# A change to a kernel

A Trainium2 kernel in raw Bass. Each change is traced through the code before it is run; then its result is given, and at the end why.

## The inputs

From the reference program:

~~~python
D_MODEL = 1024
BATCH = 1
SEQ = 256
DEPTH = 2
N_MIXERS = 2
SB_HEADS = 16
SB_HEAD_DIM = D_MODEL // SB_HEADS
Q_BLOCK = 128
D_RNN = (D_MODEL * 5) // 4
LRU_BLOCKS = 10
LRU_BLOCK_W = D_RNN // LRU_BLOCKS
CONV_W = 4
LRU_C = 8.0
D_FF = ((8 * D_MODEL // 3 + 127) // 128) * 128
N_SUB = 3
MACARON_W = 0.5
EPS = 1e-6
N_SB_LAYERS = (DEPTH + 1) // 2
N_LRU_LAYERS = DEPTH // 2
DEPTH_2 = 4
CHUNK = 64
N_MIXERS_2 = 3
MLA_HEADS = 16
QK_NOPE = 64
QK_ROPE = 32
V_HEAD = 64
Q_LORA = 384
KV_LORA = 256
ROPE_THETA = 10000.0
CONV_WIDTH = 31
POOL_WINDOWS = (2, 4, 8, 16)
POOL_GROUPS = len(POOL_WINDOWS)
D_FF_2 = 4 * D_MODEL
NORM_EPS = 1e-6
NEG_INF = -1e30
_first_inputs = second_inputs
_narrow_inputs = second_inputs
_drawn_inputs = setup_inputs
def setup_inputs(seed=0):
    out = dict(first_inputs(seed))
    for name, value in second_inputs(seed + 1).items():
        if name != "x":
            out[name + "_2"] = value
    return out
def setup_inputs(seed=0):
    import zlib
    import numpy as np
    out = dict(_drawn_inputs(seed))
    spreads = {}
    factors = {'lru_b_r': 4.537}
    for name, (base, spread) in spreads.items():
        noise = np.random.default_rng([zlib.crc32(name.encode()), seed]).standard_normal(out[name].shape)
        drawn = base * np.exp(spread * noise) if base else spread * noise
        out[name] = __import__('jax').numpy.asarray(drawn.astype(out[name].dtype))
    for name, factor in factors.items():
        out[name] = (out[name] * factor).astype(out[name].dtype)
    return out
~~~

## The kernel

This version passes the check below. Parts that the changes do not touch are left out, as marked.

~~~python
from contextlib import ExitStack
import numpy as np
import concourse.bass as bass
from concourse import mybir
F32 = mybir.dt.float32
F32R = mybir.dt.float32r
I32 = mybir.dt.int32
ALU = mybir.AluOpType
ACT = mybir.ActivationFunctionType
AX_X = mybir.AxisListType.X
P = 128
D = 1024
S = 256
KD = D // P
# ... lines 15 to 18 left out
HEADS, DH = 16, 64
NOPE, ROPE, VH = 64, 32, 64
QL, KVL = 384, 256
# ... lines 22 to 30 left out
PC = CH // 2
RAWS = 4
OPS = 4
# ... lines 34 to 43 left out
class Counts:
    def __init__(self):
        self.n = {}
    def get(self, what):
        return self.n.get(what, 0)
    def add(self, what, by):
        self.n[what] = self.get(what) + by
    def next(self, what):
        self.add(what, 1)
        return self.get(what) - 1
# ... lines 54 to 62 left out
def build(nc, t, out, stop=None):
# ... lines 64 to 66 left out
    def sem(name):
        return ctx.enter_context(nc.semaphore(name))
    with ctx:
        raw = sb("raw", [P, RAWS, CH])
        w_hi = sb("w_hi", [P, OPS, PC], F32R)
        w_lo = sb("w_lo", [P, OPS, PC], F32R)
# ... lines 73 to 75 left out
        tmp = sb("tmp", [P, KD, S])
        a_hi = sb("a_hi", [P, KD, S], F32R)
        a_lo = sb("a_lo", [P, KD, S], F32R)
        sig = sb("sig", [P, 2, 2, S])
        ev = sb("ev", [P, 2, 2, S])
        ones = sb("ones", [P, P])
        one1 = sb("one1", [P, P])
# ... lines 83 to 85 left out
        eps_col = sb("eps_col", [P, 1])
        lsp = sb("lsp", [P, 6, NB])
        rms = sb("rms", [P, 2, S])
        inv = sb("inv", [P, 2, S])
# ... lines 90 to 177 left out
        mod_used = sem("mod_used")
        turn_done = sem("turn_done")
# ... lines 180 to 185 stand in the diff
        xa_ready = sem("xa_ready")
        ahi_ready = sem("ahi_ready")
        ln_hi = sem("ln_hi")
        act_ready = sem("act_ready")
# ... lines 190 to 216 left out
        x_ready = sem("x_ready")
        tail_done = sem("tail_done")
        yg_ready = sem("yg_ready")
# ... lines 220 to 260 left out
        pool_step = sem("pool_step")
# ... lines 262 to 267 left out
        GROUPS = {"ffn1": 2, "sb": 1, "mla": 1, "ffn2": 1}
        stages, c, w, hid, grp = [], 0, 0, 0, 1
        for n, kind in enumerate(kinds):
            groups = list(range(grp, min(grp + GROUPS.get(kind, 0), len(kinds))))
# ... lines 272 to 274 left out
        if stop is not None:
            stages = stages[:stop]
        LAST_GROUP = max([0] + [h for z in stages for h in z["groups"]])
        st_pool = [z for z in stages if z["kind"] == "pool"]
        NPIECE = 2 * (stages[-1]["c"] + CHUNKS[stages[-1]["kind"]])
        act_base = [KD * (z["n"] + sum(y["kind"] == "conv" for y in stages[:z["n"]])) for z in stages]
        POST = ("mla", "ffn2", "conv", "pool")
# ... lines 282 to 287 stand in the diff
            return kinds[n - 1] not in ("ffn1", "lru")
        double = set()
        for st in stages:
# ... lines 291 to 334 left out
        def is_free(eng, w, i=0):
            eng.wait_ge(bank_free[w % 2], w // 2 + 1 + i)
# ... lines 337 to 340 left out
        def job_banks(w, n=4, width=S):
            return bk[:, 4 * (w % 2):4 * (w % 2) + n, 0:width]
        def job_flat(w, n):
            return bk[:, 4 * (w % 2):4 * (w % 2) + 4, :].rearrange("p b n -> p (b n)")[:, 0:n]
        block = ctx.enter_context(nc.Block())
        @block.sync
        def _(sp):
# ... lines 348 to 350 left out
            def plain(c, w, kt, n, col0, i=0):
# ... lines 352 to 438 left out
        def _(pool):
# ... lines 440 to 454 left out
            def mod_next(g, r):
                if r < KD:
                    mod_load(g, r)
                elif g < LAST_GROUP:
                    mod_load(g + 1, 0)
            def mod_rest(g, beside=None):
# ... lines 461 to 465 left out
                for b in range(2):
                    mod_next(g, 7 + b)
                    if beside is not None:
                        beside(3, b)
            def hid_low(n, pair, slot, width=2):
# ... lines 471 to 476 stand in the diff
            pool.affine_select(out=ident[:, :], in_=ident[:, :], compare_op=ALU.not_equal, fill=1.0, base=0,
                               pattern=[[-1, P]], channel_multiplier=1).then_inc(consts, 1)
            pool.memset(ones[:, :], 1.0 / D).then_inc(consts, 1)
            pool.memset(one1[:, :], 1.0)
# ... lines 481 to 487 left out
            pool.memset(rrow[:, 1, :], 1.0).then_inc(pool_step, 1)
            pool.wait_ge(pool_step, 2)
# ... lines 490 to 498 left out
            for st in stages:
                if st["kind"] in ("sb", "mla", "conv", "pool", "lru"):
                    is_done(pool, st["c"])
                if st["kind"] == "ffn2":
# ... lines 503 to 506 left out
                    with pool.Fori(0, 4) as i:
                        for b in range(2):
                            two_low(i, b)
# ... lines 510 to 526 stand in the diff
                        for tap in range(WIDTH):
# ... lines 528 to 533 stand in the diff
                    ins.then_inc(ph_zero, 1)
                    for q in range(4):
# ... lines 536 to 541 stand in the diff
                    for b in range(3):
# ... lines 543 to 550 stand in the diff
                    own_keys = sb_m[:, :].rearrange("p (b q) -> p b q", q=P)[:, 0:3:2, :]
                    pool.affine_select(out=own_keys, in_=own_keys, compare_op=ALU.is_gt, fill=HIDE, base=0,
# ... lines 553 to 558 stand in the diff
                        pool.wait_ge(ri_ready, n + 1)
                        pool.tensor_tensor(lri[:, n, 1, :], lri[:, n, 1, :], lxc[:, n, :], ALU.mult)\
                            .then_inc(ix_ready, 1)
                    for n in range(NB):
# ... lines 563 to 568 stand in the diff
            act.sem_inc(bank_free[0], 1)
            act.sem_inc(bank_free[1], 1)
            def pieces(a, b, i=0):
# ... lines 572 to 582 left out
            def squares(src, dst, n):
                for q in range(0, n, 2):
                    b = min(q + 2, n)
                    act.activation(dst[:, q:b, :], src[:, q:b, :], ACT.Square).then_inc(sq_ready, b - q)
            def x_squares(a, b, at, step=1):
                for j in range(a, b, step):
                    if at is not None:
                        act.wait_ge(x_ready, at + j + step)
                    act.activation(sq_pair(j // 2)[:, j % 2:j % 2 + step, :], x[:, j:j + step, :], ACT.Square)\
# ... lines 592 to 603 stand in the diff
                    if kind == "pool":
                        act.activation(ph[:, j, PADP:], tmp[:, j, :], ACT.Identity, bias=mv[:, g, j:j + 1]).then_inc(h_ready, 1)
                    else:
                        act.activation(a_hi[:, j, :], tmp[:, j, :], ACT.Identity, bias=mv[:, g, j:j + 1]).then_inc(ahi_ready, 1)
            def y_square(w, f, scale=None, bias=None):
                act.activation(sq_of(f), job_banks(w + f // 4)[:, f % 4, :], ACT.Square, bias=0.0 if bias is None else bias(f),
                               scale=1.0 if scale is None else scale(f)).then_inc(sq_ready, 1)
            def y_gated(g, w, f, scale=None, bias=None):
                act.activation(tmp[:, f, :], job_banks(w + f // 4)[:, f % 4, :], ACT.Identity, bias=0.0 if bias is None else bias(f),
                               scale=mv_g[:, g, f:f + 1] if scale is None else scale(f)).then_inc(yg_ready, 1)
            def y_first(g, w, c, b1=None, b2=None):
                is_done(act, c)
                act.wait_ge(mod_ready, g + 1)
                for f in range(4):
                    y_square(w, f, bias=b1)
                for f in range(4):
                    y_gated(g, w, f, bias=b2)
# ... lines 621 to 627 stand in the diff
                        act.wait_ge(tail_done, tail_base[g] + f - 3)
                    else:
                        is_done(act, c)
                for f, sq in ((4, 1), (4, 0), (5, 1), (5, 0), (6, 1), (7, 1), (6, 0), (7, 0)):
# ... lines 632 to 637 left out
                act.wait_ge(yg_ready, KD * (nt + 1))
                act.sem_inc(bank_free[(w + 1) % 2], 1)
            def heads_out(n, bank=4):
                if n >= 0 and n % 2 == 0 and n // 2 < HEADS // 2:
                    act.wait_ge(o_done, k.next("o") + 1)
                    act.activation(a_hi[:, n // 2, :], bk[:, bank + n // 2 % 2, 0:S], ACT.Copy).then_inc(ohi_ready, 1)
# ... lines 644 to 649 left out
            act.activation(lsp[:, 1, :], lsp[:, 0, :], ACT.Exp, scale=-1.0).then_inc(cact_ready, 1)
            pieces(0, 2)
            for st in stages:
# ... lines 653 to 673 left out
                if st["kind"] == "ffn2":
                    def relu(w, c, i, e):
                        is_done(act, c + 1 + e, i)
                        act.activation(sig[:, e, :, :], job_banks(w)[:, 2 * e:2 * e + 2, :], ACT.Relu).then_inc(sig_ready, 1)
# ... lines 678 to 693 left out
                elif st["kind"] == "mla":
                    nth = st["nth"]
# ... lines 696 to 710 stand in the diff
                    act.activation(unseen_r[:, :], unseen[:, :], ACT.Copy)
                    is_done(act, c + 4)
                    act.activation(sq_pair(1), job_banks(w + 1, 2), ACT.Square).then_inc(sq_ready, 2)
                    act.activation(sq_pair(2)[:, 0, :], job_banks(w + 1)[:, 2, :], ACT.Square).then_inc(sq_ready, 1)
                    act.activation(cn[:, 0:3, :], job_banks(w + 1, 3), ACT.Copy).then_inc(cq_out, 1)
# ... lines 716 to 722 stand in the diff
                        for e in range(2):
                            ins = act.activation(kf[0:NOPE, 8 * b + e:8 * b + 8:2, :],
                                                 job_banks(kv_job)[NOPE * e:NOPE * e + NOPE], ACT.Copy)
# ... lines 726 to 735 left out
                    for b in range(4):
                        is_done(act, c + 7 + b)
                        act.activation(qf[0:NOPE, 4 * b:4 * b + 4, :], job_banks(w + 6 + b)[0:NOPE], ACT.Copy)\
                            .then_inc(nope_out, 1)
# ... lines 740 to 746 stand in the diff
                            act.wait_ge(low_ready, m0 + m + 1)
                            if m >= 3:
                                act.wait_ge(pt_done, m0 + m - 2)
                            for n in (2 * m, 2 * m + 1):
                                for a in range(2):
                                    s = slice(P * a, P + 2 * P * a)
                                    ins = act.activation(two(mp, m)[:, n % 2, s], bk[:, 2 * (m % 2) + n % 2, s], ACT.Exp,
                                                         bias=low[:, n, a:a + 1], scale=scale,
# ... lines 755 to 768 left out
                elif st["kind"] == "conv":
                    for b in range(4):
                        pieces(p + 4 + 4 * b, p + 8 + 4 * b)
                        is_done(act, c + 1 + 2 * b)
                        for e in range(2):
                            ins = act.activation(sig[:, b % 2, e, :], job_banks(w + b)[:, e, :], ACT.Sigmoid,
                                                 bias=col("conv_b_pw1_2", KD + 2 * b + e))
                        ins.then_inc(csig_ready, 1)
                    def diagonals(n):
                        if n - CONV_DVE >= DIAGS:
                            act.wait_ge(dw_done, n - CONV_DVE - DIAGS + 1)
                        for tap in range(WIDTH):
                            ins = act.activation(diag[:, (n - CONV_DVE) % DIAGS, tap, :], ident[:, :], ACT.Copy,
                                                 scale=col("conv_w_dw_2", KD * tap + n))
                        ins.then_inc(diag_act, 1)
                    def filtered(n):
                        act.wait_ge(dw_done, n - CONV_DVE + 1)
                        act.activation(cacc[:, n, :], job_banks(w + 4)[:, n - CONV_DVE, :], ACT.Identity,
                                       bias=col("conv_b_dw_2", n)).then_inc(conv_act, 1)
# ... lines 788 to 794 stand in the diff
                    act.wait_ge(conv_act, KD - CONV_DVE)
                    act.sem_inc(bank_free[w % 2], 1)
# ... lines 797 to 802 left out
                    for j in range(KD):
                        act.wait_ge(ln_ready, j + 1)
                        act.activation(tmp[:, j, :], tmp[:, j, :], ACT.Silu, bias=col("conv_ln_b_2", j)).then_inc(silu_ready, 1)
                        act.wait_ge(silu_ready, j + 1)
                        act.activation(a_hi[:, j, :], tmp[:, j, :], ACT.Copy).then_inc(ln_hi, 1)
                    b1, b2 = lambda f: col("conv_b_pw2_2", f), lambda f: yb[:, 0, f:f + 1]
                    pieces(p + 20, p + 23)
                    act.wait_ge(yb_ready, 1)
                    y_first(g, w + 5, c + 10, b1, b2)
# ... lines 812 to 818 stand in the diff
                        for f in range(4 * m, 4 * m + 4):
                            act.wait_ge(pool_done, f + 1)
# ... lines 821 to 825 left out
                        act.wait_ge(yg_ready, KD * nt + 4 * m + 4)
                        act.sem_inc(bank_free[(w + m) % 2], 1)
                elif st["kind"] == "ffn1":
                    n = st["hid"]
                    def gated(w, slot, pair, i=0):
                        act.activation(sig[:, slot, :, :], job_banks(w, 2), ACT.Silu).then_inc(sig_ready, 1)
# ... lines 832 to 847 left out
                elif st["kind"] == "sb":
                    for b in range(4):
                        pieces(p + 4 + 4 * b, p + 8 + 4 * b)
                        is_done(act, c + 2 + 2 * b)
                        act.activation(qk[:, 4 * b:4 * b + 4, :], job_banks(w + b), ACT.Copy,
                                       scale=DH ** -0.5 if b < 2 else 1.0).then_inc(bank_free[(w + b) % 2], 1)
# ... lines 854 to 883 left out
                elif st["kind"] == "lru":
                    for b in range(5):
                        pieces(p + 4 + 4 * b, p + 8 + 4 * b)
                        is_done(act, c + 2 + 2 * b)
                        first = 4 * b
# ... lines 889 to 897 left out
                        for n in range(max(first - NB, 0), first + 4 - NB):
# ... lines 899 to 901 left out
                            act.activation(lxc[:, n, :], lxb[:, n, 0:S], ACT.Identity,
                                           bias=col("lru_conv_b", n), scale=col("lru_conv_w", n)).then_inc(xc_first, 1)
# ... lines 904 to 913 left out
                    for n in range(NB):
                        act.wait_ge(v_ready, n + 1)
                        act.activation(lri[:, n, 0, :], lri[:, n, 0, :], ACT.Sqrt).then_inc(s_ready, 1)
# ... lines 917 to 921 left out
        def _(pe):
            k = Counts()
            pe.sem_inc(piece_used, OPS)
            def piece(p, i, ready, xs, kt, outs, first, last):
                pe.wait_ge(lo_ready, 2 * RAWS + p + 1 + 8 * i)
                n = 2
                for r in range(n):
                    if ready is not None:
                        pe.wait_ge(*ready(kt + r))
                    wh, wl = (z[:, p % OPS, 512 * r:512 * r + 512] for z in (w_hi, w_lo))
                    xh, xl = (z(kt + r) for z in xs)
# ... lines 933 to 940 stand in the diff
                        pe.matmul(o, wh[:, s], xh, start=first, stop=False)
                        pe.matmul(o, wh[:, s], xl, start=False, stop=False)
                        ins = pe.matmul(o, wl[:, s], xh, start=False, stop=last)
                    return ins
                return go
# ... lines 946 to 955 left out
            def job(c, w, i, xs, kt0, kts, ready, outs=None, tail=None):
                is_free(pe, w, i)
                n = (kts + 1) // 2
                for q in range(n if tail is None else n - 1):
                    piece(2 * c + q, i, ready, xs, kt0 + 2 * q, outs or by_feature(w), q == 0, q == n - 1)
# ... lines 961 to 967 stand in the diff
                    for r in range(2):
                        wh, wl = (z[:, p % OPS, 512 * r + P * m:512 * r + P * m + P] for z in (w_hi, w_lo))
                        xh, xl = (z(kt + r) for z in xs)
                        pe.matmul(o, wh, xh, start=False, stop=False)
                        pe.matmul(o, wh, xl, start=False, stop=False)
                        ins = pe.matmul(o, wl, xh, start=False, stop=(r == 1))
                    if m < 3:
# ... lines 975 to 983 stand in the diff
                for j in range(a, b):
                    pe.wait_ge(sq_ready, k.next("sq") + 1)
                    ins = pe.matmul(job_flat(w, S), ones[:, :], sq_of(j), start=(j == 0), stop=(j == KD - 1))
# ... lines 987 to 992 stand in the diff
                    return
                is_free(pe, w)
                for q in range(2):
                    p = 2 * c + q
# ... lines 997 to 1002 stand in the diff
                            wh, wl = (z[:, (p + m // 2 * 2) % OPS, s:s + P] for z in (w_hi, w_lo))
                            pe.matmul(o, wh, a_hi[:, f, :], start=(f == 0), stop=False)
                            pe.matmul(o, wh, a_lo[:, f, :], start=False, stop=False)
                            ins = pe.matmul(o, wl, a_hi[:, f, :], start=False, stop=(f == KD - 1))
                    ins.then_inc(piece_used, 1 + 2 * q)
            def gate_up(c, w, i, second=None, act_from=None):
                is_free(pe, w, i)
                for q in range(4):
                    p = 2 * c + q
# ... lines 1012 to 1017 stand in the diff
                            o = job_banks(w)[:, q // 2 * 2 + m, :]
                            wh, wl = (z[:, p % OPS, 256 * r + P * m:256 * r + P * m + P] for z in (w_hi, w_lo))
                            pe.matmul(o, wh, a_hi[:, f, :], start=(f == 0), stop=False)
                            pe.matmul(o, wh, a_lo[:, f, :], start=False, stop=False)
# ... lines 1022 to 1025 left out
            def mean(w, src, n, ready=None):
                is_free(pe, w)
                for j in range(n):
                    if ready is not None:
                        ready(j)
                    else:
                        pe.wait_ge(sq_ready, k.next("sq") + 1)
                    ins = pe.matmul(job_flat(w, S), ones[:, :], src(j), start=(j == 0), stop=(j == n - 1))
                ins.then_inc(mean_done, 1)
# ... lines 1035 to 1037 left out
            def head_out(h, v, wt, ready, bank=4):
                m, r = h // 2, slice(DH * (h % 2), DH * (h % 2) + DH)
                pe.wait_ge(*ready)
                if h % 2 == 0 and m >= 2:
                    pe.wait_ge(oact_ready, k.get("oact") + m - 1)
# ... lines 1043 to 1066 left out
            def turned():
                pe.wait_ge(turn_read, k.get("turn"))
# ... lines 1069 to 1077 left out
            pe.matmul(bk[:, 1, 0:S], one1[0:1, :], pos_f[:, :], start=True, stop=True).then_inc(rope_in, 1)
# ... lines 1079 to 1081 left out
            for st in stages:
                c, w, g = st["c"], st["w"], st["n"]
                A = (y_hi, y_lo)
# ... lines 1085 to 1094 stand in the diff
                    gate_up(c + 2, w + 1, 0)
                    with pe.Fori(1, 4) as i:
                        for b in range(2):
# ... lines 1098 to 1100 left out
                elif st["kind"] == "mla":
                    C = (lambda f: cn_hi[:, f, :], lambda f: cn_lo[:, f, :])
                    nc_ = 3 * st["nth"]
                    def by_columns(w, starts):
                        def go(p, r, f, xs, first, last):
                            wh, wl = (z[:, p % OPS, :] for z in (w_hi, w_lo))
# ... lines 1107 to 1115 left out
                    def c_mean(bank, src):
                        for j, s in enumerate(src):
                            pe.wait_ge(sq_ready, k.next("sq") + 1)
                            ins = pe.matmul(bank, ones[:, :], s, start=(j == 0), stop=(j == len(src) - 1))
                        ins.then_inc(mean_done, 1)
                    for n, (width, starts) in enumerate(((KVL + 2 * ROPE, (0, P, KVL - NOPE)), (QL, (0, P, 2 * P)))):
                        is_free(pe, w + n)
                        go = by_columns(w + n, lambda r: [r * width + a for a in starts])
                        for q in range(4):
# ... lines 1125 to 1130 stand in the diff
                            ins.then_inc(piece_used, 1)
                            if n and q == 0:
                                c_mean(job_banks(w)[:, 3, :], [sq_pair(0)[:, j, :] for j in range(2)])
                        turned()
                    pe.wait_ge(cn_ready, nc_ + 1)
                    for b in range(2):
# ... lines 1137 to 1139 left out
                        for r in range(2):
                            pe.wait_ge(lo_ready, 2 * RAWS + p + r + 1)
                            wh, wl = (z[:, (p + r) % OPS, :] for z in (w_hi, w_lo))
# ... lines 1143 to 1152 left out
                        for a in range(2):
                            for r in range(2):
                                wh, wl = (z[:, (p + r) % OPS, 512:] for z in (w_hi, w_lo))
# ... lines 1156 to 1162 left out
                        pe.sem_inc(piece_used, 2)
# ... lines 1164 to 1245 left out
                elif st["kind"] == "pool":
                    pe.wait_ge(lo_ready, 2 * RAWS + 2 * c + 2)
                    for f in range(KD):
# ... lines 1249 to 1251 left out
                        if f % 2 == 0:
                            pe.wait_ge(act_ready, nq + f + 2)
                        o, s = job_banks(w + f // 4)[:, f % 4, :], slice(P * f, P * f + P)
                        for r in range(2):
                            wh, wl = (z[:, (2 * c + r) % OPS, s] for z in (w_hi, w_lo))
# ... lines 1257 to 1262 left out
                    pe.sem_inc(piece_used, 2)
                    y_mean(w + 2)
                elif st["kind"] == "ffn1":
# ... lines 1266 to 1271 left out
                    for b in range(8, 11):
                        gate_up(c + 2 * b, w + b, 0, second=(lambda: mod_sum(st["groups"][0], w + 9)) if b == 8 else None)
                        turned()
                    job(c + 22, w + 11, 0, H, 0, 22, lambda f: (hid_ready, 2 + st["hid"] + f // 2 + 1))
                    job(c + 28, w + 12, 0, H, 0, 22, None, tail=w + 13)
# ... lines 1277 to 1283 stand in the diff
                    is_read(pe, w + 4)
                    is_read(pe, w + 5)
# ... lines 1286 to 1310 left out
                    pe.wait_ge(oact_ready, HEADS // 2)
                    job(c + 12, w + 6, 0, A, 0, KD, None)
# ... lines 1313 to 1319 stand in the diff
                    pe.wait_ge(lw_landed, 32)
                    for n in range(NB):
# ... lines 1322 to 1330 left out
            pe.wait_ge(x_ready, x_count(LAST + 1))
# ... lines 1332 to 1337 left out
        def _(dve):
            k = Counts()
            dve.sem_inc(lo_ready, 2 * RAWS)
            dve.sem_inc(mod_used, 2)
            dve.sem_inc(hid_ready, 2)
            def own(ins):
                ins.then_inc(dve_step, 1)
                return k.next("step") + 1
            def own_wait(n):
                dve.wait_ge(dve_step, n)
# ... lines 1348 to 1357 left out
            def mod_add(g, r, h):
                cc = cact[:, 0:KD] if g < 6 else cact[:, KD:2 * KD]
                if g == 0:
                    u = 2 * r + h
                    src = first_mod[:, u % FIRSTS, :]
                    dve.wait_ge(first_landed[u % FIRSTS], 16 * (u // FIRSTS + 1))
                else:
                    src = mod_raw[:, h, :]
                    dve.wait_ge(mod_landed[h], 16 * (UNITS // 2 * (g - 1) + r + 1))
                dve.wait_ge(mod_used, UNITS * g + 2 * r + h + 1)
                a = mod_acc[:, h * MODW:(h + 1) * MODW]
                if isinstance(r, int) and r == 0:
                    dve.tensor_scalar(a, src, cc[:, 0:1], None, ALU.mult).then_inc(mod_used, 1)
                    return
                dve.scalar_tensor_tensor(out=a, in0=src, scalar=cc[:, bass.ds(r, 1)],
                                         in1=a, op0=ALU.mult, op1=ALU.add).then_inc(mod_used, 1)
            def turn_in(dst, w, n):
                dve.wait_ge(turn_done, k.next("turn") + 1)
                dve.tensor_copy(dst, job_flat(w, n)).then_inc(turn_read, 1)
            def mod_finish(g, w):
                dve.wait_ge(turn_done, k.next("turn") + 1)
                dve.tensor_tensor(mv[:, g, :], mod_out(w), mod_bias(g), ALU.add).then_inc(turn_read, 1)
                dve.wait_ge(turn_read, k.get("turn"))
# ... lines 1381 to 1386 left out
                elif g % 3 == 1:
                    ins = dve.tensor_scalar(mv_g[:, g, :], gate, 1.0, None, ALU.add)
                else:
                    ins = dve.tensor_scalar(mv_g[:, g, :], gate, 1.0, 0.5, ALU.add, ALU.mult)
                ins.then_inc(mod_ready, 1)
# ... lines 1392 to 1398 stand in the diff
                for j in range(KD):
                    dve.scalar_tensor_tensor(out=x[:, j, :], in0=x[:, j, :], scalar=col("final_norm_g", j),
                                             in1=iv, op0=ALU.mult, op1=ALU.mult).then_inc(x_ready, 1)
            def a_values(g, kind, p):
                iv = inverse()
                dve.wait_ge(mod_ready, g + 1)
                for j in range(KD + 2):
# ... lines 1406 to 1408 left out
                    if j >= 2 and kind != "pool":
                        f = j - 2
                        dve.wait_ge(ahi_ready, k.next("ahi") + 1)
                        dve.scalar_tensor_tensor(out=a_lo[:, f, :], in0=tmp[:, f, :], scalar=mv[:, g, f:f + 1],
                                                 in1=a_hi[:, f, :].bitcast(F32), op0=ALU.add, op1=ALU.subtract)\
                            .then_inc(act_ready, 1)
# ... lines 1415 to 1419 left out
            def post(p):
                if p is not None:
                    pieces(p + 2, p + 3)
# ... lines 1423 to 1430 stand in the diff
                    if q:
# ... lines 1432 to 1437 stand in the diff
                    dve.wait_ge(ohi_ready, k.next("ohi") + 1)
                    dve.tensor_tensor(a_lo[:, m, :], bk[:, bank + m % 2, 0:S], a_hi[:, m, :].bitcast(F32),
                                      ALU.subtract).then_inc(oact_ready, 1)
            def residual(w, c, m, g):
                for j in range(4):
# ... lines 1443 to 1447 left out
                    dve.scalar_tensor_tensor(out=x[:, f, :], in0=job_banks(w)[:, j, :],
                                             scalar=mv_g[:, g, f:f + 1], in1=x[:, f, :],
                                             op0=ALU.mult, op1=ALU.add).then_inc(x_ready, 1)
# ... lines 1451 to 1460 left out
            own_wait(own(dve.tensor_scalar(r, u, 2.0, None, ALU.add)))
            own_wait(own(dve.reciprocal(r2, r)))
            own_wait(own(dve.tensor_tensor(r, u, r2, ALU.mult)))
            own_wait(own(dve.tensor_tensor(r2, r, r, ALU.mult)))
            own_wait(own(dve.tensor_scalar(s, r2, 1.0 / 17, 1.0 / 15, ALU.mult, ALU.add)))
            for d in (13, 11, 9, 7, 5, 3, 1):
                own_wait(own(dve.tensor_tensor(s, s, r2, ALU.mult)))
                own_wait(own(dve.tensor_scalar(s, s, 1.0 / d, None, ALU.add)))
            own_wait(own(dve.scalar_tensor_tensor(out=s, in0=s, scalar=2.0, in1=r, op0=ALU.mult, op1=ALU.mult)))
            own_wait(own(dve.tensor_scalar(r, col("lru_lambda", 0, NB), -1.0, 0.0, ALU.mult, ALU.max)))
            own_wait(own(dve.tensor_tensor(s, s, r, ALU.add)))
# ... lines 1472 to 1474 left out
            own_wait(own(dve.tensor_copy(rcol[:, :], bk[:, 0, 0:2])))
# ... lines 1476 to 1478 left out
            own_wait(own(dve.tensor_scalar(turns_i[:, :], ang, 1.0 / (2 * np.pi), None, ALU.mult)))
            own_wait(own(dve.tensor_copy(tr, turns_i[:, :])))
            parts = two_pi_parts()
            for n, cst in enumerate(parts):
                own_wait(own(dve.scalar_tensor_tensor(out=red if n % 2 == 0 else ang, in0=tr, scalar=-cst,
# ... lines 1484 to 1493 left out
            for st in stages:
# ... lines 1495 to 1657 left out
                elif st["kind"] == "pool":
# ... lines 1659 to 1664 left out
                    for lv, win in enumerate(WINDOWS):
                        f = 2 * lv
                        if step is not None:
                            own_wait(step)
                        step = own(dve.tensor_tensor(dst[:, f:, win - 1:], src[:, f:, win - 1:],
                                                     src[:, f:, win - 1 - win // 2:PP - win // 2], ALU.add))
                        own_wait(step)
# ... lines 1672 to 1674 left out
                        own_wait(own(dve.tensor_tensor(pp[:, f:f + 2, 0:PADP], s[:, :, 0:PADP],
                                                       share[:, lv:lv + 1, :].to_broadcast([P, 2, PADP]), ALU.mult)))
                        own_wait(own(dve.tensor_tensor(pp[:, f:f + 2, 0:PADP], pp[:, f:f + 2, 0:PADP], h[:, :, 0:PADP],
                                                       ALU.subtract)))
                        dve.tensor_copy(a_hi[:, f:f + 2, :], pp[:, f:f + 2, :]).then_inc(pp_ready, 1)
                        src, dst = dst, (pb if dst is pa else pa)
                    post(None)
                elif st["kind"] == "ffn1":
# ... lines 1683 to 1698 left out
                    for b in range(8, 11):
# ... lines 1700 to 1702 left out
                        else:
                            mod_add(st["groups"][1], b - 9, 1)
                        pieces(p + 4 * b + 6, p + 4 * b + 8)
                        mod_add(st["groups"][1], b - 8, 0)
                        product(w + b, c + 2 * b + 2, b % 2, n + b)
# ... lines 1708 to 1714 stand in the diff
                        pieces(p + 4 + 2 * u, p + 6 + 2 * u)
                        mod_add(st["groups"][0], u // 2, u % 2)
                    pieces(p + 24, p + 28)
                    for m in range(HEADS // 2 + 3):
                        heads_out(2 * (m - 3), 6)
                        if m < HEADS // 2:
# ... lines 1721 to 1723 left out
                            dve.scalar_tensor_tensor(out=two(sb_s, m), in0=z_banks(m), scalar=0.0, in1=two(sb_l, m),
                                                     op0=ALU.max, op1=ALU.add).then_inc(sp_ready, 1)
# ... lines 1726 to 1732 left out
                elif st["kind"] == "lru":
                    pieces(p + 4, p + 24)
                    step = {}
                    for a in range(0, NB, 2):
                        for tap in range(1, TAPS):
                            for n in range(a, a + 2):
                                if tap == 1:
                                    dve.wait_ge(xc_first, n + 1)
                                else:
                                    own_wait(step[n])
# ... lines 1743 to 1752 left out
                    for n in range(NB):
                        own_wait(step[n])
                        dve.scalar_tensor_tensor(out=lri[:, n, 0, :], in0=lri[:, n, 0, :], scalar=1.0,
                                                 in1=lru_t(n), op0=ALU.add, op1=ALU.mult).then_inc(v_ready, 1)
# ... lines 1757 to 1797 left out
~~~

## The check

Each version is built for the chip and then run in the instruction-level simulator with its race detector on. The run must end, and the outputs must be finite and agree with the reference within bounds. A version can fail by a data race, a semaphore race, a deadlock, NaN or inf, wrong values, a read of memory that it has not written, or a refusal by the build. The simulator fills memory that was never written with NaN and refuses most reads of bytes that still belong to an earlier tile.

## Change 1, to the kernel above

~~~diff
--- before.py
+++ after.py
@@ -180,6 +180,9 @@
         turn_read = sem("turn_read")
         mod_ready = sem("mod_ready")
         sq_ready = sem("sq_ready")
+        four_ready = sem("four_ready")
+        log_ready = sem("log_ready")
+        far_ready = sem("far_ready")
         mean_done = sem("mean_done")
         rms_ready = sem("rms_ready")
         h_ready = sem("h_ready")
@@ -282,6 +285,16 @@
         def after(n):
             return "first" if n == 0 else "final" if n == 6 else "post" if kinds[n - 1] in POST else "plain"
         tail_base = [3 * sum(kd != "pool" for kd in kinds[:n]) for n in range(len(kinds))]
+        tail_squares, sq = [], 0
+        for z in stages:
+            sq += {"plain": 0}.get(after(z["n"]), KD) + {"mla": 5, "conv": KD}.get(z["kind"], 0)
+            tail_squares.append(sq)
+            sq += KD
+        roots_by, roots = [], 0
+        for z in stages:
+            roots += 1 + (after(z["n"]) == "final") + {"mla": 2, "conv": 1}.get(z["kind"], 0)
+            roots_by.append(roots + 1)
+            roots += z["kind"] in POST
         def x_count(n):
             return KD * (n + (n >= 6))
         def early(n):
@@ -471,6 +484,19 @@
                 pool.wait_ge(hhi_ready, n + 1)
                 pool.tensor_tensor(hid_lo[:, tiles(pair, width), :], ev[:, slot, :, :],
                                    hid_hi[:, tiles(pair, width), :].bitcast(F32), ALU.subtract).then_inc(hid_ready, 1)
+            def first_four(n):
+                pool.wait_ge(sq_ready, tail_squares[n] + 4)
+                pool.tensor_tensor(sig[:, 0, :, :], sig[:, 0, :, :], sig[:, 1, :, :], ALU.add).then_inc(pool_step, 1)
+                pool.wait_ge(pool_step, k.next("pstep") + 3)
+                pool.tensor_tensor(sig[:, 0, 0, :], sig[:, 0, 0, :], sig[:, 0, 1, :], ALU.add).then_inc(four_ready, 1)
+            def last_pair(n):
+                m = sum(z["kind"] in POST for z in stages[:n])
+                pool.wait_ge(rms_ready, roots_by[n])
+                pool.wait_ge(yg_ready, KD * m + KD)
+                pool.tensor_tensor(tmp[:, 6:8, :], tmp[:, 6:8, :], inv[:, (roots_by[n] - 1) % 2, :].unsqueeze(1).to_broadcast([P, 2, S]),
+                                   ALU.mult).then_inc(pool_step, 1)
+                pool.wait_ge(pool_step, k.next("pstep") + 3)
+                pool.tensor_tensor(x[:, 6:8, :], x[:, 6:8, :], tmp[:, 6:8, :], ALU.add).then_inc(far_ready, 1)
             pool.memset(eps_col[:, :], EPS)
             pool.memset(ident[:, :], 0.0).then_inc(pool_step, 1)
             pool.wait_ge(pool_step, 1)
@@ -510,17 +536,23 @@
                             if g and b == 1:
                                 mod_load(g[0], i + 1)
                     if g:
-                        for r in range(5, KD + 1):
+                        for r in range(5, KD):
                             mod_next(g[0], r)
+                    first_four(st["n"])
+                    if g:
+                        mod_next(g[0], KD)
+                    last_pair(st["n"])
                 elif st["kind"] == "mla":
                     pool.memset(unseen[:, :], 0.0).then_inc(pool_step, 1)
-                    pool.wait_ge(pool_step, 3 + k.next("pstep"))
+                    pool.wait_ge(pool_step, k.next("pstep") + 3)
                     pool.memset(unseen[:, 0:64], 1.0)
                     pool.memset(unseen[:, P + 64:2 * P], HIDE)
                     pool.memset(unseen[:, P + 320:P + 384], HIDE).then_inc(late_made, 1)
                     if st["groups"]:
                         for r in range(1, KD + 1):
                             mod_next(st["groups"][0], r)
+                    first_four(st["n"])
+                    last_pair(st["n"])
                 elif st["kind"] == "conv":
                     pool.memset(cu[:, :, 0:WIDTH - 1], 0.0).then_inc(cu_zero, 1)
                     for n in range(CONV_DVE, CONV_ACT):
@@ -528,6 +560,8 @@
                             ins = pool.tensor_scalar(diag[:, (n - CONV_DVE) % DIAGS, tap, :], ident[:, :],
                                                      col("conv_w_dw_2", KD * tap + n), None, ALU.mult)
                         ins.then_inc(diag_ready, 1)
+                    first_four(st["n"])
+                    last_pair(st["n"])
                 elif st["kind"] == "pool":
                     for buf in (ph, pa, pb):
                         ins = pool.memset(buf[:, :, 0:PADP], 0.0)
@@ -536,6 +570,7 @@
                         pool.wait_ge(pp_ready, q + 1)
                         pool.tensor_tensor(a_lo[:, 2 * q:2 * q + 2, :], pp[:, 2 * q:2 * q + 2, :],
                                            a_hi[:, 2 * q:2 * q + 2, :].bitcast(F32), ALU.subtract).then_inc(act_ready, 2)
+                    last_pair(st["n"])
                 elif st["kind"] == "ffn1":
                     g, n = st["groups"][0], st["hid"]
                     mod_rest(g, lambda i, b: hid_low(n + 2 * i + b, 2 * i + b, b))
@@ -543,8 +578,10 @@
                         if b:
                             mod_next(g + 1, b)
                         hid_low(n + 8 + b, 8 + b, b % 2)
-                    for r in range(3, KD + 1):
+                    for r in range(3, KD):
                         mod_next(g + 1, r)
+                    first_four(st["n"])
+                    mod_next(g + 1, KD)
                 elif st["kind"] == "sb":
                     pool.memset(sb_m[:, :], 0.0).then_inc(pool_step, 1)
                     pool.wait_ge(pool_step, 3 + k.next("pstep"))
@@ -553,6 +590,7 @@
                                        pattern=[[0, 2], [1, P]], channel_multiplier=-1).then_inc(later_made, 1)
                     for r in range(1, KD + 1):
                         mod_next(st["groups"][0], r)
+                    first_four(st["n"])
                 elif st["kind"] == "lru":
                     pool.memset(lxb[:, :, 0:TAPS - 1], 0.0).then_inc(xb_zero, 1)
                     for n in range(NB):
@@ -563,6 +601,7 @@
                         pool.wait_ge(y_ready, n + 1)
                         pool.tensor_tensor(y_lo(n), lg[:, n, :], y_hi(n).bitcast(F32),
                                            ALU.subtract).then_inc(lact_ready, 1)
+                    first_four(st["n"])
         @block.scalar
         def _(act):
             k = Counts()
@@ -592,12 +631,17 @@
                         .then_inc(sq_ready, step)
             def x_half(n, m, w):
                 if m:
-                    act.preload_act_table(ACT.Sqrt)
+                    act.preload_act_table_set("natural_log_exp_and_others")
                 x_squares(4 * m, 4 * m + 4, x_count(n))
                 act.sem_inc(bank_free[(w + m) % 2], 1)
+            def inverse_root(bank, scale):
+                act.wait_ge(mean_done, k.next("mean") + 1)
+                n = k.next("root")
+                act.activation(rms[:, n % 2, :], bank, ACT.Ln, bias=eps_col[:, 0:1], scale=scale).then_inc(log_ready, 1)
+                act.wait_ge(log_ready, n + 1)
+                act.activation(inv[:, n % 2, :], rms[:, n % 2, :], ACT.Exp, scale=-0.5).then_inc(rms_ready, 1)
             def root(w, scale=1.0):
-                act.wait_ge(mean_done, k.next("mean") + 1)
-                act.activation(rms[:, k.next("root") % 2, :], job_flat(w, S), ACT.Sqrt, bias=eps_col[:, 0:1], scale=scale).then_inc(rms_ready, 1)
+                inverse_root(job_flat(w, S), scale)
             def a_high(g, kind):
                 for j in range(KD):
                     act.wait_ge(xa_ready, KD * g + j + 1)
@@ -621,7 +665,7 @@
                 act.wait_ge(yg_ready, KD * k.get("tails") + 4)
                 act.sem_inc(bank_free[w % 2], 1)
             def y_tail(g, w, c, b1=None, b2=None):
-                act.preload_act_table(ACT.Sqrt)
+                act.preload_act_table_set("natural_log_exp_and_others")
                 nt = k.next("tails")
                 def tile(f):
                     if f < 7:
@@ -696,15 +740,11 @@
                     def c_high(a, b):
                         act.wait_ge(c_normed, k.next("cn") + 1)
                         act.activation(cn_hi[:, a:b, :], cn[:, a:b, :], ACT.Copy).then_inc(cnh_ready, 1)
-                    def c_root(bank, scale):
-                        act.wait_ge(mean_done, k.next("mean") + 1)
-                        act.activation(rms[:, k.next("root") % 2, :], bank, ACT.Sqrt, bias=eps_col[:, 0:1], scale=scale)\
-                            .then_inc(rms_ready, 1)
                     pieces(p + 4, p + 6)
                     is_done(act, c + 2)
                     act.activation(sq_pair(0), job_banks(w, 2), ACT.Square).then_inc(sq_ready, 2)
                     pieces(p + 6, p + 8)
-                    c_root(job_banks(w)[:, 3, :], D / KVL)
+                    inverse_root(job_banks(w)[:, 3, :], D / KVL)
                     pieces(p + 8, p + 10)
                     c_high(3, 5)
                     act.wait_ge(late_made, nth + 1)
@@ -716,7 +756,7 @@
                     act.wait_ge(cq_out, nth + 1)
                     act.sem_inc(bank_free[(w + 1) % 2], 1)
                     pieces(p + 10, p + 12)
-                    c_root(job_banks(w + 1)[:, 3, :], D / QL)
+                    inverse_root(job_banks(w + 1)[:, 3, :], D / QL)
                     for b in range(2):
                         kv_job = w + 2 + 2 * b
                         act.wait_ge(kv_done, 4 * nth + 2 * b + 1)
@@ -740,7 +780,7 @@
                         pieces(p + 16 + 2 * b, p + 18 + 2 * b)
                     scale = (NOPE + ROPE) ** -0.5
                     o0 = k.get("o")
-                    act.preload_act_table(ACT.Exp)
+                    act.preload_act_table_set("natural_log_exp_and_others")
                     m0 = HEADS // 2 * nth
                     for m in range(HEADS // 2 + 4):
                         if m < HEADS // 2:
@@ -788,7 +828,7 @@
                     diagonals(6)
                     filtered(4)
                     diagonals(7)
-                    act.preload_act_table(ACT.Sqrt)
+                    act.preload_act_table_set("natural_log_exp_and_others")
                     filtered(5)
                     filtered(6)
                     filtered(7)
@@ -812,7 +852,7 @@
                     pieces(p + 23, p + 27)
                     y_tail(g, w + 5, c + 12, b1, b2)
                 elif st["kind"] == "pool":
-                    act.preload_act_table(ACT.Sqrt)
+                    act.preload_act_table_set("natural_log_exp_and_others")
                     nt = k.next("tails")
                     act.wait_ge(yb_ready, 2)
                     for m in range(2):
@@ -933,8 +973,12 @@
                     f, l = first and r == 0, last and r == n - 1
                     ins = outs(wh, wl, xh, xl, f, l)
                 ins.then_inc(piece_used, 2 if p in double else 1)
-            def by_feature(w):
+            def by_feature(w, act_from=None):
                 def go(wh, wl, xh, xl, first, last):
+                    if first and act_from is not None:
+                        first_feature([(job_banks(w)[:, m, :], wh[:, P * m:P * m + P], wl[:, P * m:P * m + P])
+                                       for m in range(4)], act_from)
+                        return None
                     for m in range(4):
                         o = job_banks(w)[:, m, :]
                         s = slice(P * m, P * m + P)
@@ -961,7 +1005,10 @@
                 if tail is not None:
                     last_piece(2 * c + n - 1, w, xs, kt0 + 2 * n - 2, tail)
             def last_piece(p, w, xs, kt, tail):
-                sums(tail, 0, 4)
+                is_free(pe, tail)
+                pe.wait_ge(four_ready, k.next("tail") + 1)
+                pe.matmul(job_flat(tail, S), ones[:, :], sig[:, 0, 0, :], start=True, stop=False)
+                k.add("sq", 4)
                 pe.wait_ge(lo_ready, 2 * RAWS + p + 1)
                 for m in range(4):
                     o = job_banks(w)[:, m, :]
@@ -975,9 +1022,10 @@
                         ins.then_inc(tail_done, 1)
                     else:
                         ins.then_inc(piece_used, 2 if p in double else 1)
-                    if m == 2:
-                        sums(tail, 4, 5)
-                sums(tail, 5, KD)
+                sums(tail, 4, KD)
+            def keep_busy(bank, n):
+                for _ in range(n):
+                    pe.matmul(bank[:, 0:P], one1[:, :], one1[:, :], start=True, stop=True)
             def sums(w, a, b):
                 if a == 0:
                     is_free(pe, w)
@@ -987,6 +1035,14 @@
                 if b == KD:
                     ins.then_inc(mean_done, 1)
                     k.add("root", 1)
+            def first_feature(outs, act_from):
+                pe.wait_ge(ahi_ready, KD * k.next("ahi") + 1)
+                for o, wh, wl in outs:
+                    pe.matmul(o, wh, a_hi[:, 0, :], start=True, stop=False)
+                    pe.matmul(o, wl, a_hi[:, 0, :], start=False, stop=False)
+                pe.wait_ge(act_ready, act_from + 1)
+                for o, wh, wl in outs:
+                    pe.matmul(o, wh, a_lo[:, 0, :], start=False, stop=False)
             def first_gate_up(c, w, act_from, early):
                 if not early:
                     gate_up(c, w, 0, act_from=act_from)
@@ -997,6 +1053,10 @@
                     pe.wait_ge(lo_ready, 2 * RAWS + p + 3)
                     for r in range(4):
                         f = 4 * q + r
+                        if f == 0:
+                            first_feature([(job_banks(w)[:, m, :], *(z[:, (p + m // 2 * 2) % OPS, P * (m % 2):P * (m % 2) + P]
+                                                                     for z in (w_hi, w_lo))) for m in range(4)], act_from)
+                            continue
                         pe.wait_ge(act_ready, act_from + f + 1)
                         for m in range(4):
                             o, s = job_banks(w)[:, m, :], 256 * r + P * (m % 2)
@@ -1012,6 +1072,10 @@
                     pe.wait_ge(lo_ready, 2 * RAWS + p + 1 + 8 * i)
                     for r in range(4):
                         f = q % 2 * 4 + r
+                        if act_from is not None and q == 0 and f == 0:
+                            first_feature([(job_banks(w)[:, m, :], *(z[:, p % OPS, P * m:P * m + P] for z in (w_hi, w_lo)))
+                                           for m in range(2)], act_from)
+                            continue
                         if act_from is not None and q < 2:
                             pe.wait_ge(act_ready, act_from + f + 1)
                         for m in range(2):
@@ -1085,10 +1149,14 @@
                 H = (lambda f: hid_hi[:, f, :], lambda f: hid_lo[:, f, :])
                 if st["late"]:
                     mod_sum(st["late"], w + 1)
+                if after(g) == "post":
+                    keep_busy(job_banks(w)[:, 3, :], 12)
                 if after(g) != "plain":
                     sums(w, 0, KD)
+                    keep_busy(job_banks(w)[:, 3, :], 8)
                 nq = act_base[g]
                 act_in = lambda f: (act_ready, nq + f + 1)
+                first_in = lambda f: act_in(f) if f else (ahi_ready, KD * k.get("ahi") + 1)
                 if st["kind"] == "ffn2":
                     first_gate_up(c, w, nq, early(g))
                     turned()
@@ -1125,6 +1193,10 @@
                             p = 2 * (c + 2 * n) + q
                             pe.wait_ge(lo_ready, 2 * RAWS + p + 1)
                             for r in range(2):
+                                if n == 0 and q + r == 0:
+                                    first_feature([(job_banks(w)[:, m, :], w_hi[:, p % OPS, a:a + P], w_lo[:, p % OPS, a:a + P])
+                                                   for m, a in enumerate(starts)], nq)
+                                    continue
                                 if n == 0:
                                     pe.wait_ge(*act_in(2 * q + r))
                                 ins = go(p, r, 2 * q + r, A, q == 0 and r == 0, q == 3 and r == 1)
@@ -1277,7 +1349,8 @@
                 elif st["kind"] == "sb":
                     for i in range(2):
                         for b in range(2):
-                            job(c + 2 * b, w + b, i, A, 0, KD, act_in if i + b == 0 else None)
+                            job(c + 2 * b, w + b, i, A, 0, KD, first_in if i + b == 0 else None,
+                                by_feature(w, nq) if i + b == 0 else None)
                             turned()
                     for b in range(2):
                         job(c + 8 + 2 * b, w + 4 + b, 0, A, 0, KD, None, by_token(w + 4 + b))
@@ -1313,7 +1386,7 @@
                     job(c + 14, w + 7, 0, A, 0, KD, None, tail=w + 8)
                 elif st["kind"] == "lru":
                     for b in range(5):
-                        job(c + 2 * b, w + b, 0, A, 0, KD, act_in if b == 0 else None)
+                        job(c + 2 * b, w + b, 0, A, 0, KD, first_in if b == 0 else None, by_feature(w, nq) if b == 0 else None)
                         turned()
                     is_read(pe, w + 3)
                     is_read(pe, w + 4)
@@ -1392,7 +1465,6 @@
             def inverse():
                 s = k.get("rms") % 2
                 dve.wait_ge(rms_ready, k.next("rms") + 1)
-                own_wait(own(dve.reciprocal(inv[:, s, :], rms[:, s, :])))
                 return inv[:, s, :]
             def final_norm():
                 iv = inverse()
@@ -1423,8 +1495,8 @@
                 iv = inverse()
                 n = KD * k.next("posts")
                 step = []
-                for q in range(5):
-                    if q < 4:
+                for q in range(4):
+                    if q < 3:
                         dve.wait_ge(yg_ready, n + 2 * q + 2)
                         step.append(own(dve.tensor_tensor(tmp[:, 2 * q:2 * q + 2, :], tmp[:, 2 * q:2 * q + 2, :],
                                                           iv.unsqueeze(1).to_broadcast([P, 2, S]), ALU.mult)))
@@ -1432,6 +1504,9 @@
                         r = slice(2 * q - 2, 2 * q)
                         own_wait(step[q - 1])
                         dve.tensor_tensor(x[:, r, :], x[:, r, :], tmp[:, r, :], ALU.add).then_inc(x_ready, 2)
+                dve.wait_ge(x_ready, x_count(g) + 6)
+                dve.wait_ge(far_ready, n // KD + 1)
+                dve.sem_inc(x_ready, 2)
             def heads_out(n, bank=4):
                 if n >= 0 and n % 2 == 0 and n // 2 < HEADS // 2:
                     m = n // 2
@@ -1708,7 +1783,10 @@
                     for m in range(2):
                         for u in range(6 - m):
                             pieces(p + 48 + 12 * m + 2 * u, p + 50 + 12 * m + 2 * u)
-                            mod_add(st["groups"][1], (5 + 6 * m + u) // 2, (5 + 6 * m + u) % 2)
+                            if u < 6 - 2 * m:
+                                mod_add(st["groups"][1], (5 + 7 * m + u) // 2, (5 + 7 * m + u) % 2)
+                        if m == 0:
+                            mod_add(st["groups"][1], 5, 1)
                         residual(w + 11 + m, c + 28 + 6 * m, m, g)
                 elif st["kind"] == "sb":
                     for u in range(10):
~~~

### Trace

**Step 1. Hunks in order.**
- Semaphores `four_ready`, `log_ready`, `far_ready` are added.
- The tables `tail_squares` and `roots_by` are added.
- Pool gains `first_four` (adds the squares in `sig`) and `last_pair` (tmp and x tiles 6 and 7). Their calls go into the stage branches, with some `mod_next` calls moved.
- ACT: `inverse_root` does Ln into `rms`, then Exp into `inv`. Table preloads are renamed.
- PE: `first_feature` splits the first feature into hi and lo phases. `last_piece` uses one matmul on the summed squares. `keep_busy` writes dummy matmuls to bank 3 of `job_banks(w)`. The callers in mla, sb and lru are adapted.
- DVE: `inverse` loses its reciprocal, the post loop drops to three pairs plus a handover, and the ffn1 `mod_add` calls are rescheduled.

**Step 2. pool_step.** Setup brings it to 2. Each later user increments once and waits for `k.next("pstep") + 3`: 3, 4, 5 and so on. The second add in `first_four` and in `last_pair` increments another semaphore, so the numbering stays one to one.

**Step 3. first_four.** The wait is `tail_squares[n] + 4`. For a first stage the count is 8 for its opening norm, then 4 of the tail. `sq += {"plain": 0}.get(after, KD)` gives the 8, and mla adds its 5 (2+2+1, as its ACT lines show). The sum lands in `sig[:, 0, 0, :]`. PE waits for `four_ready` at `k.next("tail") + 1`, then `k.add("sq", 4)` skips the four squares. The pool stage calls no `first_four` and uses `y_mean` with no tail, so the counts agree.

**Step 4. Inverse root.** Ln reads PSUM and writes `rms`. ACT then waits on its own `log_ready` at n+1, so Exp reads finished data. exp(-0.5 ln v) is v to the power -1/2. The Trainium skill (ScalarE activation page) puts exp and ln in `natural_log_exp_and_others`. DVE waits for `rms_ready`, now raised by the Exp that writes `inv`. The removed `own_wait(own(...reciprocal...))` ordered that reciprocal. Closed.

**Step 5. last_pair and x_ready.** For stage n, `roots_by` gives roots before it, its opening and inner ones, plus 1 for the tail root. The slot `(roots_by - 1) % 2` matches that root. Pool waits for `KD * m + KD` of `yg_ready`, so tmp 6 and 7 are written. DVE raises `x_ready` by 6, waits for `x_count(g) + 6`, waits for `far_ready`, then adds 2. The six earlier increments are complete before the extra two, so thresholds keep their meaning.

**Step 6. first_feature.** Counter `ahi` on PE advances once per stage that makes `a_hi`. The pool kind raises `h_ready` instead and has no call. In sb, `first_in(0)` reads `k.get("ahi")` before `k.next`, giving the same threshold. The product order is hi·hi, lo·hi, then hi·lo after `act_ready`. Only the first matmul of each bank has `start=True`, and the four outputs lie in separate banks. In `job`, the None returned for r=0 is replaced at r=1 before `ins.then_inc`. Closed.

**Step 7. ffn1 mod schedule.** Old units: m=0 gives 5..10, m=1 gives 11..15. New: 5..10, then `mod_add(..., 5, 1)` is unit 11, then (12+u) for u=0..3 gives 12..15. The set is unchanged. Could Pool's `mod_next(7)` before `first_four` hang PE? It needs row 6, units 12 and 13, which follow DVE pieces up to p+64. PE stops only at piece p+66, so those slots come free. No cycle.

**Step 8. keep_busy after the sums.** `sums(w, 0, KD)` begins with `is_free(pe, w)`, so the 8 dummies write a bank already released. Later writes there are also from PE.

**Step 9. keep_busy before the sums.** In a "post" stage:
`if after(g) == "post": keep_busy(job_banks(w)[:, 3, :], 12)`, and only afterwards `sums(w, 0, KD)` with `is_free(pe, w)`. What does bank 3 of this half hold? Take conv with base w0: its y jobs are w0+5 and w0+6, and the tail mean is w0+7. `y_tail` releases `bank_free[(w+1) % 2]`, the half of w0+6, and the next stage begins at w0+8, the same parity. Contiguous numbering is also what `w // 2 + 1` needs. With w0 even, w0+6 uses banks 0..3. Bank 3 holds feature 7, and `keep_busy` writes bank 3 columns 0..127.

**Step 10. Does anything else order it?** ACT's order is (4,1),(4,0),(5,1),(5,0),(6,1),(7,1),(6,0),(7,0). PE's last tail matmul waits for `sq_ready` of feature 7, raised by the sixth item. `y_gated` of 6 and then of 7 come later, and the latter reads `job_banks(w + f // 4)[:, 3, :]` in full. PE then goes to the next stage. Between the two only `if st["late"]: mod_sum(st["late"], w + 1)` can stand. If that runs and waits for half w+1, it would cover the read, because ACT releases the tail half after its `yg_ready` wait. How `late` is filled is not printed. However, conv and pool have no entry in `GROUPS`, so the stage after them has no modulation group newly left over. There nothing printed makes PE wait for `yg_ready` or `bank_free`.

**Step 11. Effect.** PE can write feature 7's bank while ACT still has to read it. The Trainium skill (PSUM page) treats a TensorE write and a ScalarE read on one bank and quadrant as a collision. It also lets matmuls start in program order with no regard to ACT. The dummy values 1.0·1.0 could also corrupt y. The old code ordered this through `is_free` inside `sums`.

**Step 12. Weighing.** Semaphore counts, the root chain, the split feature and the mod schedule close. The unguarded access is the early `keep_busy`, whose write precedes the only wait releasing that half. A race detector would report the unordered pair before any value check. The remaining doubt is the unseen `late` and the unseen end of the conv stage on PE. The forecast is a data race in PSUM.

Verdict before the run: it fails with a data race (chance of passing: 14 in 100).

### Result

The version passed the check. It also gave the right result on a Trainium2 chip.

## Why change 1 passed

A near version failed with a semaphore race:

~~~text
SemaphoreRace: Activation (I-4021) waits for semaphore $160 x_ready >= 60, which can be met by DVE (I-23362) (incremented it to 60) and also by DVE (I-23366) (incremented it to 64): on hardware the wait may pass after either.
~~~

From that version to this one:

~~~diff
--- before.py
+++ after.py
@@ -1505,4 +1505,5 @@
                         own_wait(step[q - 1])
                         dve.tensor_tensor(x[:, r, :], x[:, r, :], tmp[:, r, :], ALU.add).then_inc(x_ready, 2)
+                dve.wait_ge(x_ready, x_count(g) + 6)
                 dve.wait_ge(far_ready, n // KD + 1)
                 dve.sem_inc(x_ready, 2)
~~~

The easiest place to break is the handover of `x_ready` in `post`. DVE adds tiles 0 to 5 in three pairs, each with `.then_inc(x_ready, 2)`. Pool adds tiles 6 and 7 and raises `far_ready`, for which DVE issues `dve.sem_inc(x_ready, 2)`. `far_ready` says nothing about DVE's own adds. In between stands `dve.wait_ge(x_ready, x_count(g) + 6)`, so all three adds have counted before the last 2 are given.

The near version lacks only that wait, and its run shows the cost. From a base of 56 the adds bring 58, 60 and 62, and the handover brings 64. ACT's wait for 60 could be met by the increment to 60 or by the one to 64, because an add might still be unfinished when the handover was issued. ACT could then square tiles whose add was not finished. With the wait, the handover starts from 62.

The rule comes from the message: a wait must not be satisfiable by an increment that it did not count, unless that increment is ordered after the wait or after the increments that the wait counted. The PSUM page supports it: a semaphore update on a sequencer instruction such as this bare `sem_inc`, with no covering wait or drain before it, does not signal the producing engine instruction's completion. The result states that this version was also right on the chip. The near version on a chip is not run.

The trace in hindsight. Step 9 went wrong. It took the tail mean as a job of its own and put the next stage at w0+8. The printed code points to w0+7, the tail's own number. `root` and `inverse_root` raise no `bank_free`. `sums(w, 0, KD)` and `first_gate_up(c, w, nq, early(g))` use the same `w`, so a mean takes no separate turn.

For conv, w0+7 shares its half with w0+5. `y_first` releases that half after its `yg_ready` wait, and `is_free(pe, tail)` in `last_piece` has already waited for the release when `keep_busy` runs. Bank 3 then holds feature 3, already read, while the tail mean lies in bank 0. The base table is not printed, so this numbering is inferred.

Steps 10, 11 and 12 inherit the error: feature 7 lies in the other half, and no second wait is needed. The passing version does not have the named fault. Step 5 read the `x_ready` handover correctly, but did not say that `far_ready` alone leaves DVE's adds uncovered.

To carry over. When part of a counted update moves to another engine and a bare `sem_inc` reports it, check that it is ordered after the earlier increments on that semaphore, as by the issuing engine's wait here, or after the waits that count them. Before claiming a PSUM bank overlap, derive which jobs own a release from the `bank_free` increments.
